# MoE entry reworked: router slot counting on F32R operands in reused buffers, early half of the normalised stream, shorter PE filler, and an earlier weight split in the RG-LRU tail

A Trainium2 kernel in raw Bass, reviewed for correctness before it was run.

## The reference

~~~python
import jax, jax.numpy as jnp
from jax import lax
import numpy as np
D_MODEL = 1024
BATCH = 1
SEQ = 256
DEPTH = 2
CHUNK = 64
N_MIXERS = 2
LRU_WIDTH = D_MODEL
LRU_BLOCKS = 8
LRU_BLOCK = LRU_WIDTH // LRU_BLOCKS
CONV_WIDTH = 4
LRU_C = 8.0
FOX_HEADS = 16
FOX_HEAD_DIM = D_MODEL // FOX_HEADS
Q_BLOCK = 2 * CHUNK
D_FF = 7 * D_MODEL // 2
N_EXPERTS = 8
TOP_K = 2
RMS_EPS = 1e-6
N_LRU = (DEPTH + 1) // 2
N_FOX = DEPTH // 2
N_DENSE = (DEPTH + 1) // 2
N_MOE = DEPTH // 2
kernel_name = "hybrid_rglru_fox_moe_trunk"
def rms_norm(x, g):
    xf = x.astype(jnp.float32)
    y = xf * lax.rsqrt(jnp.mean(xf * xf, axis=-1, keepdims=True) + RMS_EPS)
    return (y * g.astype(jnp.float32)).astype(x.dtype)
def _lin_combine(c1, c2):
    a1, b1 = c1
    a2, b2 = c2
    return a1 * a2, a2 * b1 + b2
def rg_lru_mixer(h, w_in, conv_w, conv_b, w_a, b_a, w_x, b_x, log_lambda, w_out):
    B, S, _ = h.shape
    proj = h @ w_in
    y_branch, x_branch = jnp.split(proj, 2, axis=-1)
    y_branch = jax.nn.gelu(y_branch)
    xc = lax.conv_general_dilated(
        x_branch, conv_w[:, None, :].astype(x_branch.dtype), window_strides=(1,),
        padding=[(CONV_WIDTH - 1, 0)], dimension_numbers=('NWC', 'WIO', 'NWC'),
        feature_group_count=LRU_WIDTH) + conv_b
    xb = xc.reshape(B, S, LRU_BLOCKS, LRU_BLOCK)
    r = jax.nn.sigmoid(jnp.einsum('bshi,hij->bshj', xb, w_a).reshape(B, S, LRU_WIDTH) + b_a)
    gi = jax.nn.sigmoid(jnp.einsum('bshi,hij->bshj', xb, w_x).reshape(B, S, LRU_WIDTH) + b_x)
    log_a = -LRU_C * r.astype(jnp.float32) * jax.nn.softplus(-log_lambda.astype(jnp.float32))
    a = jnp.exp(log_a)
    mult = jnp.sqrt(-jnp.expm1(2.0 * log_a))
    b = mult * (gi * xc).astype(jnp.float32)
    _, hseq = lax.associative_scan(_lin_combine, (a, b), axis=1)
    return (hseq.astype(h.dtype) * y_branch) @ w_out
def fox_mixer(h, w_in, b_f, q_gain, k_gain, w_out):
    B, S, D = h.shape
    proj = h @ w_in
    q, k, v, g, f = jnp.split(proj, [D, 2 * D, 3 * D, 4 * D], axis=-1)
    q = rms_norm(q.reshape(B, S, FOX_HEADS, FOX_HEAD_DIM), q_gain)
    k = rms_norm(k.reshape(B, S, FOX_HEADS, FOX_HEAD_DIM), k_gain)
    v = v.reshape(B, S, FOX_HEADS, FOX_HEAD_DIM)
    log_f = jax.nn.log_sigmoid(f.astype(jnp.float32) + b_f.astype(jnp.float32))
    F = jnp.cumsum(log_f, axis=1).transpose(0, 2, 1)
    qh = q.transpose(0, 2, 1, 3)
    kh = k.transpose(0, 2, 1, 3)
    vh = v.transpose(0, 2, 1, 3)
    nb = S // Q_BLOCK
    q_blocks = qh.reshape(B, FOX_HEADS, nb, Q_BLOCK, FOX_HEAD_DIM).transpose(2, 0, 1, 3, 4)
    F_blocks = F.reshape(B, FOX_HEADS, nb, Q_BLOCK).transpose(2, 0, 1, 3)
    key_pos = jnp.arange(S)
    scale = FOX_HEAD_DIM ** -0.5
    def attend(args):
        qb, Fq, blk = args
        s = jnp.einsum('bhqd,bhkd->bhqk', qb, kh, preferred_element_type=jnp.float32) * scale
        s = s + Fq[..., None] - F[:, :, None, :]
        q_pos = blk * Q_BLOCK + jnp.arange(Q_BLOCK)
        s = jnp.where(key_pos[None, :] <= q_pos[:, None], s, -jnp.inf)
        p = jax.nn.softmax(s, axis=-1)
        return jnp.einsum('bhqk,bhkd->bhqd', p.astype(vh.dtype), vh)
    o = lax.map(attend, (q_blocks, F_blocks, jnp.arange(nb)))
    o = o.transpose(1, 0, 3, 2, 4).reshape(B, S, D)
    o = o * jax.nn.sigmoid(g)
    return o @ w_out
def swiglu(h, w_gate, w_up, w_down):
    return (jax.nn.silu(h @ w_gate) * (h @ w_up)) @ w_down
def moe_swiglu(h, router, w_gate, w_up, w_down):
    B, S, D = h.shape
    t = h.reshape(B * S, D)
    logits = (t @ router).astype(jnp.float32)
    top_v, top_i = lax.top_k(logits, TOP_K)
    w = jax.nn.softmax(top_v, axis=-1)
    combine = jnp.sum(jax.nn.one_hot(top_i, N_EXPERTS, dtype=jnp.float32) * w[..., None], axis=1)
    out = jnp.zeros_like(t)
    for e in range(N_EXPERTS):
        out = out + combine[:, e:e + 1].astype(t.dtype) * swiglu(t, w_gate[e], w_up[e], w_down[e])
    return out.reshape(B, S, D)
def setup_inputs(seed: int = 0) -> dict:
    key = jax.random.key(seed)
    ks = jax.random.split(key, 24)
    f32 = jnp.float32
    nrm = lambda k, shape, s: jax.random.normal(k, shape, f32) * s
    D = D_MODEL
    u = jax.random.uniform(ks[8], (N_LRU, LRU_WIDTH), f32, minval=0.9, maxval=0.999)
    a0 = u ** (1.0 / LRU_C)
    log_lambda = jnp.log(a0) - jnp.log1p(-a0)
    return {
        "x": nrm(ks[0], (BATCH, SEQ, D), 1.0),
        "norm_mix": 1.0 + nrm(ks[1], (DEPTH, D), 0.01),
        "norm_ffn": 1.0 + nrm(ks[2], (DEPTH, D), 0.01),
        "lru_w_in": nrm(ks[3], (N_LRU, D, 2 * LRU_WIDTH), D ** -0.5),
        "lru_conv_w": nrm(ks[4], (N_LRU, CONV_WIDTH, LRU_WIDTH), CONV_WIDTH ** -0.5),
        "lru_conv_b": nrm(ks[5], (N_LRU, LRU_WIDTH), 0.01),
        "lru_w_a": nrm(ks[6], (N_LRU, LRU_BLOCKS, LRU_BLOCK, LRU_BLOCK), LRU_BLOCK ** -0.5),
        "lru_b_a": nrm(ks[7], (N_LRU, LRU_WIDTH), 0.01),
        "lru_w_x": nrm(ks[9], (N_LRU, LRU_BLOCKS, LRU_BLOCK, LRU_BLOCK), LRU_BLOCK ** -0.5),
        "lru_b_x": nrm(ks[10], (N_LRU, LRU_WIDTH), 0.01),
        "lru_log_lambda": log_lambda,
        "lru_w_out": nrm(ks[11], (N_LRU, LRU_WIDTH, D), LRU_WIDTH ** -0.5),
        "fox_w_in": nrm(ks[12], (N_FOX, D, 4 * D + FOX_HEADS), D ** -0.5),
        "fox_b_f": jax.random.uniform(ks[13], (N_FOX, FOX_HEADS), f32, minval=1.0, maxval=6.0),
        "fox_q_gain": 1.0 + nrm(ks[14], (N_FOX, FOX_HEAD_DIM), 0.01),
        "fox_k_gain": 1.0 + nrm(ks[15], (N_FOX, FOX_HEAD_DIM), 0.01),
        "fox_w_out": nrm(ks[16], (N_FOX, D, D), D ** -0.5),
        "ffn_w_gate": nrm(ks[17], (N_DENSE, D, D_FF), D ** -0.5),
        "ffn_w_up": nrm(ks[18], (N_DENSE, D, D_FF), D ** -0.5),
        "ffn_w_down": nrm(ks[19], (N_DENSE, D_FF, D), D_FF ** -0.5),
        "moe_router": nrm(ks[20], (N_MOE, D, N_EXPERTS), D ** -0.5),
        "moe_w_gate": nrm(ks[21], (N_MOE, N_EXPERTS, D, D_FF), D ** -0.5),
        "moe_w_up": nrm(ks[22], (N_MOE, N_EXPERTS, D, D_FF), D ** -0.5),
        "moe_w_down": nrm(ks[23], (N_MOE, N_EXPERTS, D_FF, D), D_FF ** -0.5),
    }
def reference(x, norm_mix, norm_ffn, lru_w_in, lru_conv_w, lru_conv_b, lru_w_a, lru_b_a,
              lru_w_x, lru_b_x, lru_log_lambda, lru_w_out, fox_w_in, fox_b_f, fox_q_gain,
              fox_k_gain, fox_w_out, ffn_w_gate, ffn_w_up, ffn_w_down, moe_router,
              moe_w_gate, moe_w_up, moe_w_down):
    for i in range(DEPTH):
        j = i // 2
        hn = rms_norm(x, norm_mix[i])
        if i % N_MIXERS == 0:
            x = x + rg_lru_mixer(hn, lru_w_in[j], lru_conv_w[j], lru_conv_b[j], lru_w_a[j],
                                 lru_b_a[j], lru_w_x[j], lru_b_x[j], lru_log_lambda[j], lru_w_out[j])
        else:
            x = x + fox_mixer(hn, fox_w_in[j], fox_b_f[j], fox_q_gain[j], fox_k_gain[j], fox_w_out[j])
        hn = rms_norm(x, norm_ffn[i])
        if i % 2 == 0:
            x = x + swiglu(hn, ffn_w_gate[j], ffn_w_up[j], ffn_w_down[j])
        else:
            x = x + moe_swiglu(hn, moe_router[j], moe_w_gate[j], moe_w_up[j], moe_w_down[j])
    return x
_drawn_inputs = setup_inputs
def setup_inputs(seed=0):
    import zlib
    import numpy as np
    out = dict(_drawn_inputs(seed))
    spreads = {}
    factors = {'lru_b_a': 8.0, 'lru_b_x': 4.031, 'fox_q_gain': 4.012, 'fox_k_gain': 4.042}
    for name, (base, spread) in spreads.items():
        noise = np.random.default_rng([zlib.crc32(name.encode()), seed]).standard_normal(out[name].shape)
        drawn = base * np.exp(spread * noise) if base else spread * noise
        out[name] = __import__('jax').numpy.asarray(drawn.astype(out[name].dtype))
    for name, factor in factors.items():
        out[name] = (out[name] * factor).astype(out[name].dtype)
    return out
~~~

## The kernel before

This version passed the check below.

Parts that the change does not touch are left out, as marked.

~~~python
from contextlib import ExitStack
import concourse.bass as bass
from concourse import mybir
P = 128
D = 1024
KT = D // P
T = 256
TT = T // P
F = 3584
CW = 512
UK = 4
FC = F // CW
H = 16
HD = D // H
E = 8
CONV = 4
LRU_C = 8.0
EPS = 1e-6
NEG = -1e30
BIG = 3e38
HR = 4
LR = 3
RR = 6
FFN_UNITS = FC * 6
N_IN = 8
N_FFN = N_IN + 4
N_FOX = N_FFN + FFN_UNITS
N_FOXOUT = N_FOX + 16
N_MOE = N_FOXOUT + 4
EARLY = (N_MOE + FFN_UNITS - RR - 2, N_MOE + FFN_UNITS - RR - 1)
# ... lines 31 to 34 left out
ALU = mybir.AluOpType
ACT = mybir.ActivationFunctionType
AX_X = mybir.AxisListType.X
# ... lines 38 to 41 left out
PAIRS = 4
PAIR_W = [2 * CW, 2 * CW, 2 * CW, CW]
PAIR_U = [w // CW * 2 for w in PAIR_W]
# ... lines 45 to 65 left out
TABLES = {"H": group_table(1), "HL": group_table(2)}
# ... lines 67 to 84 left out
FIRST_H = Group("H", N_MOE, 0)
SECOND_H = Group("H", N_MOE + FFN_UNITS, 1)
PAIRS_M = N_MOE + 2 * FFN_UNITS
LOOPS, LOOPS_MAX = 2, 7
NC = 4 + 2 * (LOOPS_MAX + 1)
# ... lines 90 to 96 left out
def hybrid_trunk(nc, x, norm_mix, norm_ffn, lru_w_in, lru_conv_w, lru_conv_b, lru_w_a, lru_b_a, lru_w_x, lru_b_x,
                 lru_log_lambda, lru_w_out, fox_w_in, fox_b_f, fox_q_gain, fox_k_gain, fox_w_out, ffn_w_gate,
                 ffn_w_up, ffn_w_down, moe_router, moe_w_gate, moe_w_up, moe_w_down, out):
    with ExitStack() as ctx:
        def sem(name):
            return ctx.enter_context(nc.semaphore(name))
        def sb(name, shape, dt=F32, where=None):
            return (where or ctx).enter_context(nc.sbuf_tensor(name, shape, dt))
        ps = ctx.enter_context(nc.psum_tensor("ps", [P, 8, CW], F32))
# ... lines 106 to 108 left out
        X = sb("X", [P, TT, D])
# ... lines 110 to 136 left out
        PAR_CONVW, PAR_CONVB, PAR_BA, PAR_BX, PAR_LAM, PAR_MIX, PAR_FFN = 0, 32, 40, 48, 56, 64, 80
        GAIN = [PAR_MIX, PAR_FFN, PAR_MIX + KT, PAR_FFN + KT]
# ... lines 139 to 169 left out
        with ExitStack() as a3:
# ... lines 171 to 175 left out
            V = sb("V", [P, TT, D], where=a3)
            pT = sb("pT", [P, 2, 4, P], where=a3)
        with ExitStack() as a4:
# ... lines 179 to 183 left out
            sb("aT_home", [P, 4 * D], where=a4)
            hn_hi = sb("hn_hi", [P, TT, D], F32R, where=a4)
            hn_lo = sb("hn_lo", [P, TT, D], F32R, where=a4)
            with ExitStack() as g4:
                gb = sb("gb", [P, D], where=g4)
            gt = sb("gt", [P, 2 * CW], where=a4)
            with ExitStack() as l4:
                gl = sb("gl", [P, 2 * CW], where=l4)
            gl_r = sb("gl_r", [P, 2 * CW], F32R, where=a4)
            S = sb("S", [P, TT, 2 * P], F32R, where=a4)
            ST = sb("ST", [P, 2, T], F32R, where=a4)
            tk = sb("tk", [P, 12, TT, E], where=a4)
            with ExitStack() as e4:
                early_b = sb("early_b", [P, UK * CW], where=e4)
            aTl = sb("aTl", [P, 2, 2 * UK, P], F32R, where=a4)
            tv = sb("tv", [P, 8, TT], where=a4)
            srt = sb("srt", [P, 2, E], where=a4)
            order = sb("order", [P, E, E], where=a4)
            vals = sb("vals", [P, 6, E], where=a4)
            prod = sb("prod", [P, 6, E, E], where=a4)
            ranked = sb("ranked", [P, 6, E], where=a4)
            tab = sb("tab", [P, 5, NC], where=a4)
            cols = sb("cols", [P, 2 * TT, 2], where=a4)
            weight = sb("weight", [P, 2], where=a4)
        probs = [rows3[:, i * 12 * P:(i + 1) * 12 * P].rearrange("p (a k) -> p a k", k=P) for i in range(2)]
        qf = xpad[:, :, 0:T]
        early = [rows3[:, 0:UK * CW], early_b[:]]
        hTf_hi, hTf_lo = (h[:].rearrange("p k t -> p (k t)") for h in (hT_hi, hT_lo))
        xg_hi, xg_lo = (h[:, 0:D].rearrange("p (k s) -> p k s", s=P) for h in (hTf_hi, hTf_lo))
        y_hi = (hTf_hi[:, D:2 * D], yl_hi[:])
        y_lo = (hTf_lo[:, D:2 * D], yl_lo[:])
        gl_lo = gl_r[HD:P]
        O_BANKS = (4, 5, 6, 7)
        X_BANKS = (1, 4)
        T_BANK0 = (0, 4, 0, 0)
        LEFT, RIGHT = range(UK), range(UK, KT)
        T_BANK = {"H": (2, 2), "HL": (0, 4)}
        landed = [sem(f"landed{i}") for i in range(RR)]
        hi_done = sem("hi_done")
        lo_done = sem("lo_done")
        used = sem("used")
        x_in, par_in, wax_in, small_in, gb_in = (sem(s) for s in ("x_in", "par_in", "wax_in", "small_in", "gb_in"))
        consts, pow_done, gx_done = sem("consts"), sem("pow_done"), sem("gx_done")
        par_T, xn_T, gate_r, gate_i, f_mm, f_cum, f_T, qk_T, scored, probs_T, pv_done, o_T, routed, slotted = (
            sem(s) for s in ("par_T", "xn_T", "gate_r", "gate_i", "f_mm", "f_cum", "f_T", "qk_T", "scored",
                             "probs_T", "pv_done", "o_T", "routed", "slotted"))
        sumsq, h_hi, lam_exp, small_hi, xp_in, gelu, sig_r, sig_i, a_exp, th_done, mult_done, z_hi = (
            sem(s) for s in ("sumsq", "h_hi", "lam_exp", "small_hi", "xp_in", "gelu", "sig_r", "sig_i", "a_exp",
                             "th_done", "mult_done", "z_hi"))
        f_silu, f_ahi, squared, f_exp, fT_hi_done, qk_done, v_done, g_sig, exped, pT_done, o_hi, w_exp, hn_hi_done = (
            sem(s) for s in ("f_silu", "f_ahi", "squared", "f_exp", "fT_hi_done", "qk_done", "v_done", "g_sig",
                             "exped", "pT_done", "o_hi", "w_exp", "hn_hi_done"))
# ... lines 236 to 353 left out
        def _(pool):
            pool.memset(ident[:], 0.0).then_inc(consts, 1)
            pool.memset(upper[:], 1.0).then_inc(consts, 1)
            pool.memset(mask[:], 0.0).then_inc(consts, 1)
            pool.memset(ones[:], 1.0).then_inc(consts, 1)
            pool.memset(mhalf[:], -0.5).then_inc(consts, 1)
            pool.iota(iota[:], [[1, P]], base=1, channel_multiplier=0,
# ... lines 361 to 369 left out
            def rms_pow(r):
                pool.wait_ge(ms_done, r + 1)
                pool.tensor_tensor(rstd[:, 2 * r:2 * r + 2], ms[:, 2 * r:2 * r + 2], mhalf[:, 0:2],
                                   ALU.pow).then_inc(pow_done, 1)
            rms_pow(0)
            pool.dma_start(wf[:], fox_w_in[0][:, 4 * D:4 * D + H].rearrange("(k p) h -> p k h", p=P)
# ... lines 376 to 384 left out
            for cc in range(4):
                pool.wait_ge(ssq_done, 2 * cc + 2)
                pool.tensor_tensor(ssq[:, 2], ssq[:, 1], mhalf[:], ALU.pow).then_inc(pow_done, 1)
                pool.wait_ge(pow_done, 3 + 2 * cc + 1)
                pool.tensor_tensor(ssq[:, 2].rearrange("p (t h) -> p t h", t=TT),
                                   ssq[:, 2].rearrange("p (t h) -> p t h", t=TT),
                                   rstd[:, 4:6].unsqueeze(2).to_broadcast([P, TT, 8]), ALU.mult).then_inc(pow_done, 1)
            pool.wait_ge(o_T, 4)
            pool.dma_start(gb[:], norm_ffn[1].partition_broadcast(P)).then_inc(gb_in, 16)
            pool.wait_ge(x_done, 6)
            pool.memset(tab[:], 0.0).then_inc(zeros, 1)
# ... lines 396 to 399 left out
        def _(act):
            nxt = [1]
            def hi_to(n, group=None):
                first = 0 if group is None else group.m0
                last = N_MOE + LR - 1 if group is None else first + group.jobs * FFN_UNITS - 1
                while first + nxt[0] <= min(first + n, last):
# ... lines 406 to 414 left out
                    if m >= HR:
                        act.wait_ge(used, (group or FIRST_H).units(m - HR + 1 - (group or FIRST_H).m0))
                    nc.scalar.activation(whi[:, m % HR], src, ACT.Copy).then_inc(hi_done, 1)
                    nxt[0] += 1
            def squares(r):
# ... lines 420 to 427 left out
            def transposed_hi(r, ks=range(KT)):
                for k in ks:
                    act.wait_ge(xn_T, 4 * r + k // 2 + 1)
                    nc.scalar.activation(hT_hi[:, k], ps[:, T_BANK0[r] + k // 2, (k % 2) * T:(k % 2 + 1) * T], ACT.Copy,
                                         scale=par[:, GAIN[r] + k:GAIN[r] + k + 1]).then_inc(h_hi, 1)
            for load in par_loads[0:4]:
                act.dma_start(*load).then_inc(par_in, 16)
            act.wait_ge(x_in, 32)
            squares(0)
            act.wait_ge(pow_done, 1)
            nc.scalar.activation(xn[:, 1], X[:, 1], ACT.Copy, scale=rstd[:, 1:2]).then_inc(xn_act, 1)
            act.wait_ge(par_done, 1)
            for k in LEFT:
                act.wait_ge(xn_T, k // 2 + 1)
                nc.scalar.activation(h_f[:, k], ps[:, k // 2, (k % 2) * T:(k % 2 + 1) * T], ACT.Copy,
                                     scale=par[:, GAIN[0] + k:GAIN[0] + k + 1]).then_inc(h_f_done, 1)
            transposed_hi(0, RIGHT)
            hi_to(1)
# ... lines 446 to 449 left out
            for ch in range(2):
                hi_to(2 * ch + 3)
                act.wait_ge(used, 2 * ch + 2)
                for i in range(2):
                    bank = 4 + 2 * ch + i
                    nc.scalar.activation(xpad[:, 4 * ch + 2 * i:4 * ch + 2 * i + 2, CONV - 1:],
                                         ps[:, bank].rearrange("p (c t) -> p c t", t=T), ACT.Copy).then_inc(xp_in, 1)
            def gates(ch):
                for ready, done, dst, half, bank0 in ((gate_r, sig_r, rg, 0, 4), (gate_i, sig_i, gi, KT, 6)):
# ... lines 459 to 471 left out
            def z_to_hi(g):
                act.wait_ge(z_done, g + 1)
                act.wait_ge(used, 7 + g)
                nc.scalar.activation(hT_hi[:, 4 * g:4 * g + 4], yb[:, 4 * g:4 * g + 4], ACT.Copy).then_inc(z_hi, 1)
            hi_to(6)
            act.wait_ge(lam_done, 2)
# ... lines 478 to 496 left out
            act.wait_ge(small_in, 16 * 7)
            nc.scalar.activation(wf2[:, :, 0:H], wf[:], ACT.Copy).then_inc(small_hi, 1)
            nc.scalar.activation(rw2[:, :, 0:E], rw[:], ACT.Copy).then_inc(small_hi, 1)
            hi_to(N_FFN)
            transposed_hi(1, LEFT)
# ... lines 502 to 505 left out
            transposed_hi(1, RIGHT)
            act.wait_ge(pow_done, 2)
            for c in range(FC):
                hi_to(N_FFN + base(c) + (4 if c else 5))
# ... lines 510 to 512 left out
                for t in range(TT):
                    nc.scalar.activation(sil[:, t], ps[:, t], ACT.Silu, scale=rstd[:, 2 + t:3 + t]).then_inc(f_silu, 1)
                hi_to(N_FFN + base(c) + 7)
                act.wait_ge(ff_T, c + 1)
                nc.scalar.activation(fT_hi[:, c % 2].rearrange("p c t -> p (c t)"),
                                     ps[:, 2:4].rearrange("p b n -> p (b n)"), ACT.Copy).then_inc(f_ahi, 1)
            hi_to(N_FOX + 1)
            transposed_hi(2, LEFT)
# ... lines 521 to 524 left out
            for cc in range(5):
# ... lines 526 to 539 left out
                if 1 <= cc <= 4:
# ... lines 541 to 544 left out
                    nc.scalar.activation(dst.rearrange("p c t -> p (c t)"),
                                         ps[:, 2 * q:2 * q + 2].rearrange("p b n -> p (b n)"), ACT.Copy,
                                         scale=qkg[:, q // 2:q // 2 + 1]).then_inc(qk_done, 1)
                if cc == 4:
                    for t in range(TT):
                        nc.scalar.activation(V[:, t, 0:CW], ps[:, bank + t], ACT.Copy,
                                             scale=rstd[:, 4 + t:5 + t]).then_inc(v_done, 1)
                if cc == 2:
                    act.wait_ge(f_T, 1)
                    nc.scalar.activation(nFT[0:H, :], ps[0:H, 0, 0:T], ACT.Copy).then_inc(fT_hi_done, 1)
            def exps_first(i):
                a = 3 * (1 - i % 2)
# ... lines 557 to 568 left out
            def probs_hi(*rounds):
                for r in rounds:
# ... lines 571 to 573 left out
                    nc.scalar.activation(pT[:, r % 2].rearrange("p a k -> p (a k)"),
                                         ps[:, 3 * (1 - r // 3 % 2) + r % 3], ACT.Copy).then_inc(pT_done, 1)
            def late_values_hi():
                act.wait_ge(used, N_FOX + 14)
# ... lines 578 to 585 left out
            def outputs_T_hi(*rounds):
                for r in rounds:
                    act.wait_ge(o_T, r + 1)
                    nc.scalar.activation(oT_hi[:, 2 * r:2 * r + 2].rearrange("p k t -> p (k t)"), ps[:, O_BANKS[r]],
                                         ACT.Copy).then_inc(o_hi, 1)
            hi_to(N_FOX + 12)
            exps_first(0)
# ... lines 593 to 605 left out
            exps_second(2)
            hi_to(N_FOXOUT)
            probs_hi(6)
            exps_first(3)
            probs_hi(7)
            late_values_hi()
            exps_second(3)
            probs_hi(8)
            hi_to(N_FOXOUT + 1)
            probs_hi(9, 10)
            outputs_T_hi(0, 1)
            probs_hi(11)
            hi_to(N_FOXOUT + 2)
            gate_sigmoid(1)
            hi_to(N_FOXOUT + 3)
            outputs_T_hi(2, 3)
            hi_to(N_MOE + 1)
            transposed_hi(3, LEFT)
            stream_squares(3, 0)
            transposed_hi(3, RIGHT)
            stream_squares(3, 1)
            hi_to(N_MOE + 2)
            for t in range(TT):
                act.wait_ge(hn_done, t + 1)
                nc.scalar.activation(hn_hi[:, t], hn[:, t], ACT.Copy).then_inc(hn_hi_done, 1)
            def both(bank, n=2 * CW):
                return ps[:, bank:bank + 2].rearrange("p b n -> p (b n)")[:, 0:n]
            def pair_view():
                return ps[:, 4:8].rearrange("p b n -> p (b n)").rearrange("p (k c) -> p k c", c=2 * P)
            def gathered_hi(group):
                act.wait_ge(m_gat, group.nth(1, 2))
                if group.jobs == 1:
                    nc.scalar.activation(xg_hi[:].rearrange("p k s -> p (k s)"), both(4), ACT.Copy).then_inc(m_xh, 1)
                else:
                    nc.scalar.activation(xg_hi[:], pair_view()[:, :, 0:P], ACT.Copy)
                    nc.scalar.activation(xl[:, :, 0:HD], pair_view()[:, :, P:P + HD], ACT.Copy).then_inc(m_xh, 1)
            def gathered_lo(group):
                act.wait_ge(m_gat, group.nth(2, 2))
                if group.jobs == 1:
                    nc.scalar.activation(xg_lo[:].rearrange("p k s -> p (k s)"), both(6), ACT.Copy).then_inc(m_xl, 1)
                else:
                    nc.scalar.activation(xg_lo[:], pair_view()[:, :, 0:P], ACT.Copy)
                    nc.scalar.activation(xl[:, :, HD:P], pair_view()[:, :, P:P + HD], ACT.Copy).then_inc(m_xl, 1)
            def y_to_hi(job, done, weighed):
                act.wait_ge(used, done)
                act.wait_ge(m_ST, weighed)
                nc.scalar.activation(y_hi[job], both(2 * job), ACT.Copy, scale=weight[:, job:job + 1]
                                     ).then_inc(m_yhi, 1)
            def silu(group, p):
                act.wait_ge(used, group.units(group.unit("G", 0, p, -1) + 1))
                nc.scalar.activation(gt[:, 0:PAIR_W[p]], both(4, PAIR_W[p]), ACT.Silu).then_inc(m_silu, 1)
            def act_T_hi(group, p):
                bank = T_BANK[group.kinds][p > 0]
                act.wait_ge(m_T, group.nth(p + 1, PAIRS))
                nc.scalar.activation(aT_hi[:, p % 2].rearrange("p a s -> p (a s)")[:, 0:PAIR_W[p]],
                                     both(bank, PAIR_W[p]), ACT.Copy).then_inc(m_thi, 1)
            def light_copy(group, kind, p):
                act.wait_ge(used, group.units(group.unit(kind, 1, p, -1) + 1))
# ... lines 664 to 766 left out
        def _(pe):
# ... lines 768 to 830 left out
            def lru_gates(ch):
                for g, (bank0, done, read) in enumerate(((4, gate_r, sig_r), (6, gate_i, sig_i))):
                    for i in range(4):
# ... lines 834 to 838 left out
                        mm(ps[:, bank0 + i // 2, (i % 2) * T:(i % 2 + 1) * T], wax[:, g, c], xc[:, c],
                           start=i % 2 == 0, stop=True, skip_group_check=True).then_inc(done, 1)
            pe.wait_ge(par_done, 1)
            landed_unit(4)
# ... lines 843 to 925 left out
            for cc in range(5):
# ... lines 927 to 942 left out
                if cc == 2:
# ... lines 944 to 946 left out
                    mm(ps[:, 7, 64 + H:64 + 2 * H], upper[:], fx[:, 7, 1], start=False, stop=True,
                       skip_group_check=True).then_inc(f_cum, 1)
                if 1 <= cc <= 4:
                    qk_transposes(cc - 1)
# ... lines 951 to 1080 left out
            out_unit(2)
            def keep_busy(count):
                for n in range(count):
                    mm(ps[:, 4 + n % 2], ident_r[:], hT_hi[:, 0:2].rearrange("p k t -> p (k t)"), start=True,
                       stop=True)
            def router(ks):
                for k in ks:
                    pe.wait_ge(h_lo, 24 + k + 1)
                    for t in range(TT):
                        hi, lo = of_hT(k, t)
                        for n, a in enumerate((hi, lo)):
                            ins = mm(ps[:, 7, t * 2 * E:(t + 1) * 2 * E], a, rw2[:, k],
                                     start=t == 0 and k == 0 and n == 0, stop=k == KT - 1 and n == 1,
                                     skip_group_check=True)
                return ins
            out_unit(3, 0, 1)
            stream_transposes(3, 0)
            out_unit(3, 2, 3)
            router(LEFT)
            stream_transposes(3, 1)
            keep_busy(3)
            router(RIGHT).then_inc(routed, 1)
            keep_busy(8)
            pe.wait_ge(picked, 1)
            sel = tk[:, 9]
            mm(ps[:, 7, 32:32 + E], upper[:], sel[:, 0], start=True, stop=True, skip_group_check=True)
            mm(ps[:, 7, 40:40 + E], ones[:], sel[:, 0], start=False, stop=False, skip_group_check=True)
            mm(ps[:, 7, 40:40 + E], upper[:], sel[:, 1], start=False, stop=True, skip_group_check=True)
            mm(ps[:, 7, 64:64 + E], ones[:], sel[:, 0], start=False, stop=False, skip_group_check=True)
            mm(ps[:, 7, 64:64 + E], ones[:], sel[:, 1], start=False, stop=True,
               skip_group_check=True).then_inc(slotted, 1)
            keep_busy(9)
            def gather(group, part):
                pe.wait_ge(m_S, group.nth(1))
                h, wide = (hn_hi, hn_lo)[part], group.jobs * P
                per = CW // wide
                for k in range(KT):
                    bank = 4 + k // per + (2 * part if group.jobs == 1 else 0)
                    for t in range(TT):
                        ins = mm(ps[:, bank, k % per * wide:(k % per + 1) * wide], h[:, t, k * P:(k + 1) * P],
                                 S[:, t, 0:wide], start=k % per == 0 and t == 0, stop=t == 1, skip_group_check=True)
                ins.then_inc(m_gat, 1)
            def scatter(jobs, j):
                for t in range(TT):
                    for job in jobs:
                        for q, y in enumerate((y_hi[job], y_lo[job])):
                            ins = mm(ps[:, 2 * j + t], ST[:, job, t * P:(t + 1) * P], y[:, j * CW:(j + 1) * CW],
                                     start=job == jobs[0] and q == 0, stop=job == jobs[-1] and q == 1)
                ins.then_inc(m_scat[j], 1)
            def selection_transposes(group):
                for job in range(group.jobs):
                    for t in range(TT):
                        mm(ps[:, 0, job * T + t * P:job * T + (t + 1) * P], S[:, t, job * P:(job + 1) * P],
                           ident_r[:], start=job == 0 and t == 0, stop=True, skip_group_check=True)
                for job in range(group.jobs):
                    for t in range(TT):
                        ins = mm(ps[:, 1, 2 * job:2 * job + 2], S[:, t, job * P:(job + 1) * P].bitcast(F32),
                                 cols[:, TT + t], start=job == 0 and t == 0, stop=t == 1, skip_group_check=True)
                ins.then_inc(m_TS, 1)
            def act_transposes(group, p):
# ... lines 1141 to 1254 left out
            def pair(group, following):
# ... lines 1256 to 1315 left out
                else:
                    last_unit(group, PAIRS - 1, 1)
            pe.wait_ge(hn_hi_done, 2)
            gather(FIRST_H, 0)
            pe.wait_ge(hn_lo_done, 2)
            gather(FIRST_H, 1)
            single(FIRST_H, SECOND_H)
# ... lines 1323 to 1341 left out
        def _(dve):
# ... lines 1343 to 1348 left out
            def lo_to(n, group=None):
                first = 0 if group is None else group.m0
                last = N_MOE + LR - 1 if group is None else first + group.jobs * FFN_UNITS - 1
                while first + nxt[0] <= min(first + n, last):
# ... lines 1353 to 1358 left out
                    nc.vector.tensor_tensor(wlo[:, m % LR], src, whi[:, m % HR].bitcast(F32),
                                            ALU.subtract).then_inc(lo_done, 1)
                    nxt[0] += 1
            def mean_squares(r):
# ... lines 1363 to 1401 left out
            nc.vector.memset(xpad[:, :, 0:CONV - 1], 0.0).then_inc(edges, 1)
            dve.wait_ge(pow_done, 1)
            nc.vector.tensor_scalar(xn[:, 0], X[:, 0], rstd[:, 0:1], None, ALU.mult).then_inc(xn_done, 1)
            dve.wait_ge(par_T, 1)
            nc.vector.tensor_copy(par[:], ps[:, 7, 0:96]).then_inc(par_done, 1)
# ... lines 1407 to 1442 left out
            def z_to_lo(g):
                cs = slice(4 * g, 4 * g + 4)
                dve.wait_ge(z_hi, g + 1)
                nc.vector.tensor_tensor(hT_lo[:, cs], yb[:, cs], hT_hi[:, cs].bitcast(F32), ALU.subtract
                                        ).then_inc(z_lo, 1)
            for g in range(2):
                q = qf[:, 4 * g:4 * g + 4]
                dve.wait_ge(sig_i, 4 * g + 4)
                nc.vector.scalar_tensor_tensor(out=gi[:, 4 * g:4 * g + 4], in0=gi[:, 4 * g:4 * g + 4], scalar=1.0,
                                               in1=xc[:, 4 * g:4 * g + 4], op0=ALU.add, op1=ALU.mult
                                               ).then_inc(gx_done, 1)
                dve.wait_ge(a_exp, 4 * g + 4)
                link(nc.vector.tensor_tensor(q, av[:, 4 * g:4 * g + 4], av[:, 4 * g:4 * g + 4], ALU.mult))
                dve.wait_ge(th_done, 4 * g + 4)
                nc.vector.scalar_tensor_tensor(out=q, in0=q, scalar=1.0, in1=rg[:, 4 * g:4 * g + 4], op0=ALU.add,
                                               op1=ALU.mult).then_inc(m2_done, 1)
                if g == 0:
                    lo_to(7)
            for g in range(2):
                cs = slice(4 * g, 4 * g + 4)
                dve.wait_ge(mult_done, g + 1)
                dve.wait_ge(gx_done, g + 1)
                link(nc.vector.tensor_tensor(gi[:, cs], qf[:, cs], gi[:, cs], ALU.mult))
                for c in range(4 * g, 4 * g + 4):
                    ins = nc.vector.tensor_tensor_scan(xc[:, c], av[:, c], gi[:, c], 0.0, ALU.mult, ALU.add)
                link(ins)
                dve.wait_ge(gelu, g + 1)
                nc.vector.tensor_tensor(yb[:, cs], xc[:, cs], yb[:, cs], ALU.mult).then_inc(z_done, 1)
                if g == 0:
                    lo_to(8)
                    z_to_lo(0)
            lo_to(9)
            z_to_lo(1)
            dve.wait_ge(consts, 10)
            nc.vector.tensor_copy(ident_r[:], ident[:]).then_inc(const_r, 1)
            nc.vector.tensor_tensor(head_row[:], ident[:, 0:H], ident[:, 32:32 + H], ALU.add).then_inc(const_r, 1)
            nc.vector.tensor_copy(mask_r[:], mask[:]).then_inc(const_r, 1)
            nc.vector.tensor_copy(shift[HD:P, 0:HD], ident[HD:P, HD:P]).then_inc(const_r, 1)
            nc.vector.tensor_copy(shift[HD:P, HD:P], ident[HD:P, 0:HD]).then_inc(const_r, 1)
            nc.vector.tensor_copy(iota2[:].rearrange("p (q s) -> p q s", q=2),
                                  iota[:, 0:HD].unsqueeze(1).to_broadcast([P, 2, HD])).then_inc(const_r, 1)
            dve.wait_ge(small_in, 16 * 7)
            nc.vector.tensor_scalar(qkg[:, 0:1], qkg[:, 0:1], float(HD) ** -0.5, None, ALU.mult).then_inc(qkg_done, 1)
            for j in range(2):
                lo_to(N_IN + j + 4)
# ... lines 1488 to 1500 left out
            transposed_lo(1, RIGHT)
            dve.wait_ge(pow_done, 2)
            for c in range(FC):
                lo_to(N_FFN + base(c) + 5)
# ... lines 1505 to 1524 left out
            stream_mean_squares(2, 1)
            dve.wait_ge(pow_done, 3)
            link(nc.vector.tensor_tensor(rms2, rstd[:, 4:6], rstd[:, 4:6], ALU.mult))
            link(nc.vector.tensor_scalar(rms2, rms2, 1.0 / HD, None, ALU.mult))
            for cc in range(5):
# ... lines 1530 to 1561 left out
                if cc < 4:
                    dve.wait_ge(pow_done, 3 + 2 * cc + 2)
                    nc.vector.tensor_tensor(xn[:, cc % 2].rearrange("p (h d) -> p h d", d=HD),
                                            ps[:, bank:bank + 2].rearrange("p b (h d) -> p (b h) d", d=HD),
# ... lines 1566 to 1572 left out
                if cc == 2:
                    dve.wait_ge(fT_hi_done, 1)
                    nc.vector.tensor_tensor(nFT[32:32 + H, :], ps[0:H, 0, 0:T], nFT[0:H, :].bitcast(F32),
                                            ALU.subtract).then_inc(fT_lo_done, 1)
            def row_max_first(i):
                a = 3 * (1 - i % 2)
# ... lines 1579 to 1601 left out
            def outputs_T_lo(*rounds):
                for r in rounds:
                    dve.wait_ge(o_hi, r + 1)
                    nc.vector.tensor_tensor(oT_lo[:, 2 * r:2 * r + 2].rearrange("p k t -> p (k t)"), ps[:, O_BANKS[r]],
                                            oT_hi[:, 2 * r:2 * r + 2].rearrange("p k t -> p (k t)").bitcast(F32),
                                            ALU.subtract).then_inc(o_lo, 1)
            row_max_first(0)
            row_max_second(0)
# ... lines 1610 to 1618 left out
            row_max_first(3)
            row_max_second(3)
            lo_to(N_FOXOUT)
            outputs_T_lo(0, 1)
            lo_to(N_FOXOUT + 1)
            outputs(2)
            outputs(3)
            lo_to(N_FOXOUT + 3)
            outputs_T_lo(2, 3)
            for j in range(2):
                lo_to(N_MOE + j)
                dve.wait_ge(used, N_FOXOUT + j + 3)
                add_to_x(X_BANKS[j], j)
                if j == 0:
                    lo_to(N_MOE + 1)
                    transposed_lo(3, LEFT)
                    stream_mean_squares(3, 0)
            rank = tk[:, 1]
            for t in range(TT):
                ins = nc.vector.tensor_scalar(rank[:, t], iota[:, 0:E], -1.0, float(E + 1), ALU.mult, ALU.add)
            link(ins)
            link(nc.vector.tensor_tensor(order[:], iota[:, 0:E].unsqueeze(2).to_broadcast([P, E, E]),
                                         iota[:, 0:E].unsqueeze(1).to_broadcast([P, E, E]), ALU.is_gt))
            transposed_lo(3, RIGHT)
            stream_mean_squares(3, 1)
            def bc(a):
                return a.unsqueeze(2).to_broadcast([P, TT, E])
            dve.wait_ge(routed, 1)
            halves = ps[:, 7, 0:TT * 2 * E].rearrange("p (t h e) -> p t h e", t=TT, h=2)
            logits = tk[:, 0]
            link(nc.vector.tensor_copy(tk[:, 10], halves[:, :, 0]))
            link(nc.vector.tensor_tensor(logits, halves[:, :, 1], tk[:, 10], ALU.add))
            def theirs(a):
                return a.unsqueeze(2).to_broadcast([P, TT, E, E])
            def own(a):
                return a.unsqueeze(3).to_broadcast([P, TT, E, E])
            above, level = prod[:, 0:TT], prod[:, TT:2 * TT]
            nc.vector.tensor_tensor(level, theirs(logits), own(logits), ALU.is_equal)
            link(nc.vector.tensor_tensor(above, theirs(logits), own(logits), ALU.is_gt))
            link(nc.vector.tensor_tensor(level, level, order[:].unsqueeze(1).to_broadcast([P, TT, E, E]), ALU.mult))
            link(nc.vector.tensor_tensor(above, above, level, ALU.add))
            link(nc.vector.tensor_reduce(tk[:, 2].rearrange("p t e -> p (t e)"),
                                         above.rearrange("p t e f -> p (t e) f"), AX_X, ALU.add))
            nc.vector.tensor_scalar(tk[:, 9], tk[:, 2], 1.5, None, ALU.is_lt).then_inc(picked, 1)
            nc.vector.tensor_scalar(tk[:, 3], tk[:, 2], 0.0, None, ALU.is_equal)
            nc.vector.tensor_scalar(tk[:, 6], tk[:, 2], 1.0, None, ALU.is_equal)
            dve.wait_ge(pow_done, 12)
            dve.wait_ge(gb_in, 16)
            for t in range(TT):
                nc.vector.scalar_tensor_tensor(out=hn[:, t], in0=X[:, t], scalar=rstd[:, 6 + t:7 + t], in1=gb[:],
                                               op0=ALU.mult, op1=ALU.mult).then_inc(hn_done, 1)
            dve.wait_ge(slotted, 1)
            link(nc.vector.tensor_tensor(vals[:, 0:2], ps[:, 7, 32:48].rearrange("p (t e) -> p t e", e=E), tk[:, 9],
                                         ALU.mult))
            for t in range(TT):
                ins = nc.vector.tensor_scalar(S[:, t, 0:P], iota[:], vals[:, t, 0:1], None, ALU.is_equal)
            ins.then_inc(m_S, 1)
            nc.vector.tensor_copy(vals[:, 5], ps[:, 7, 64:64 + E])
            nc.vector.tensor_scalar(vals[:, 4], iota[:, 0:E], -1.0, None, ALU.add)
            nc.vector.scalar_tensor_tensor(out=srt[:, 0], in0=ps[:, 7, 64:64 + E], scalar=float(E), in1=rank[:, 0],
                                           op0=ALU.mult, op1=ALU.add)
            for t in range(TT):
                dve.wait_ge(hn_hi_done, t + 1)
                nc.vector.tensor_tensor(hn_lo[:, t], hn[:, t], hn_hi[:, t].bitcast(F32), ALU.subtract
                                        ).then_inc(hn_lo_done, 1)
            link(nc.vector.scalar_tensor_tensor(out=tk[:, 4], in0=tk[:, 3], scalar=-BIG, in1=logits, op0=ALU.mult,
                                                op1=ALU.add))
            nc.vector.tensor_reduce(tv[:, 0], logits, AX_X, ALU.max)
            link(nc.vector.tensor_reduce(tv[:, 1], tk[:, 4], AX_X, ALU.max))
            link(nc.vector.tensor_tensor(tv[:, 2], tv[:, 1], tv[:, 0], ALU.subtract))
            nc.vector.tensor_tensor(tv[:, 2], tv[:, 2], rstd[:, 6:8], ALU.mult).then_inc(w_diff, 1)
            lo_to(N_MOE + 2)
            dve.wait_ge(w_exp, 1)
            link(nc.vector.tensor_scalar(tv[:, 4], tv[:, 3], 1.0, None, ALU.add))
            link(nc.vector.reciprocal(tv[:, 5], tv[:, 4]))
            link(nc.vector.tensor_tensor(tv[:, 6], tv[:, 3], tv[:, 5], ALU.mult))
            link(nc.vector.tensor_tensor(tk[:, 7], tk[:, 3], bc(tv[:, 5]), ALU.mult))
            link(nc.vector.tensor_tensor(tk[:, 8], tk[:, 6], bc(tv[:, 6]), ALU.mult))
            nc.vector.tensor_tensor(vals[:, 2:4], tk[:, 7], tk[:, 8], ALU.add)
            link(nc.vector.memset(srt[:, 0, 0:1], BIG))
            nc.vector.tensor_copy(cols[:, TT:2 * TT, 0:1], vals[:, 2:4, 0:1])
            nc.vector.memset(cols[:, TT:2 * TT, 1:2], 0.0).then_inc(m_col, 1)
            def rank_experts():
                link(nc.vector.tensor_tensor(order[:], srt[:, 0].unsqueeze(1).to_broadcast([P, E, E]),
                                             srt[:, 0].unsqueeze(2).to_broadcast([P, E, E]), ALU.is_ge))
                link(nc.vector.tensor_reduce(srt[:, 1], order[:], AX_X, ALU.add))
# ... lines 1705 to 1751 left out
            def act_T_lo(group, p):
                n, bank = PAIR_W[p], T_BANK[group.kinds][p > 0]
                dve.wait_ge(m_thi, group.nth(p + 1, PAIRS))
                nc.vector.tensor_tensor(aT_lo[:, p % 2].rearrange("p a s -> p (a s)")[:, 0:n], both(bank, n),
                                        aT_hi[:, p % 2].rearrange("p a s -> p (a s)")[:, 0:n].bitcast(F32),
                                        ALU.subtract).then_inc(m_tlo, 1)
            def light_product(group, p):
                n = PAIR_W[p]
# ... lines 1760 to 1764 left out
            def light_T_lo(group, p):
                n = PAIR_W[p] // P
                dve.wait_ge(l_thi, group.light(p + 1, PAIRS))
                nc.vector.tensor_tensor(aTl[:, p % 2, 0:n, HD:P],
                                        both(6 if p else 2).rearrange("p (a s) -> p a s", s=P)[:, 0:n, 0:HD],
                                        aTl[:, p % 2, 0:n, 0:HD].bitcast(F32), ALU.subtract).then_inc(l_tlo, 1)
            def finished(group, following):
                lo_to(group.jobs * FFN_UNITS - 1, group)
# ... lines 1773 to 1855 left out
_INS = ['x', 'norm_mix', 'norm_ffn', 'lru_w_in', 'lru_conv_w', 'lru_conv_b', 'lru_w_a', 'lru_b_a', 'lru_w_x',
        'lru_b_x', 'lru_log_lambda', 'lru_w_out', 'fox_w_in', 'fox_b_f', 'fox_q_gain', 'fox_k_gain', 'fox_w_out',
        'ffn_w_gate', 'ffn_w_up', 'ffn_w_down', 'moe_router', 'moe_w_gate', 'moe_w_up', 'moe_w_down']
_OUTS = [((1, T, D), 'float32')]
def kernel(**inputs):
# ... lines 1861 to 1866 left out
    for name in _INS:
        a = _np.ascontiguousarray(inputs[name])
        arrays[f"in_{name}_dram"] = a
        args.append(nc.dram_tensor(f"in_{name}_dram", a.shape, _mybir.dt.from_np(a.dtype), kind="ExternalInput").ap())
    for i, (shape, dtype) in enumerate(_OUTS):
        dt = _mybir.dt.from_np(_np.dtype(dtype))
        args.append(nc.dram_tensor(f"out_{i}_dram", shape, dt, kind="ExternalOutput").ap())
# ... lines 1874 to 1877 left out
~~~

## The change

The change shortens the critical path between the router logits and the first expert gather. The slot-counting matmuls move from fp32 to F32R by copying `upper` and `ones` into the finished attention mask and writing the selection into the finished `wf2`, so less `keep_busy` filler is needed. The gain product for token tile 0 is formed before the RMS factor is known, and that factor is applied later inside the hi/lo split. In the RG-LRU tail, weight unit 9 is split before the second group of scans, so PE gets it sooner.

~~~diff
--- before.py
+++ after.py
@@ -204,8 +204,10 @@
             ranked = sb("ranked", [P, 6, E], where=a4)
             tab = sb("tab", [P, 5, NC], where=a4)
             cols = sb("cols", [P, 2 * TT, 2], where=a4)
             weight = sb("weight", [P, 2], where=a4)
+        upper_r, ones_r = mask_r[:, 0:P], mask_r[:, P:T]
+        sel_r = wf2[:, 0, 0:TT * E].rearrange("p (t e) -> p t e", t=TT)
         probs = [rows3[:, i * 12 * P:(i + 1) * 12 * P].rearrange("p (a k) -> p a k", k=P) for i in range(2)]
         qf = xpad[:, :, 0:T]
         early = [rows3[:, 0:UK * CW], early_b[:]]
         hTf_hi, hTf_lo = (h[:].rearrange("p k t -> p (k t)") for h in (hT_hi, hT_lo))
@@ -623,12 +625,14 @@
             transposed_hi(3, LEFT)
             stream_squares(3, 0)
             transposed_hi(3, RIGHT)
             stream_squares(3, 1)
+            act.wait_ge(hn_done, 1)
+            act.wait_ge(pow_done, 12)
+            nc.scalar.activation(hn_hi[:, 0], hn[:, 0], ACT.Copy, scale=rstd[:, 6:7]).then_inc(hn_hi_done, 1)
+            act.wait_ge(hn_done, 2)
+            nc.scalar.activation(hn_hi[:, 1], hn[:, 1], ACT.Copy).then_inc(hn_hi_done, 1)
             hi_to(N_MOE + 2)
-            for t in range(TT):
-                act.wait_ge(hn_done, t + 1)
-                nc.scalar.activation(hn_hi[:, t], hn[:, t], ACT.Copy).then_inc(hn_hi_done, 1)
             def both(bank, n=2 * CW):
                 return ps[:, bank:bank + 2].rearrange("p b n -> p (b n)")[:, 0:n]
             def pair_view():
                 return ps[:, 4:8].rearrange("p b n -> p (b n)").rearrange("p (k c) -> p k c", c=2 * P)
@@ -1099,18 +1103,17 @@
             router(LEFT)
             stream_transposes(3, 1)
             keep_busy(3)
             router(RIGHT).then_inc(routed, 1)
-            keep_busy(8)
+            keep_busy(4)
             pe.wait_ge(picked, 1)
-            sel = tk[:, 9]
-            mm(ps[:, 7, 32:32 + E], upper[:], sel[:, 0], start=True, stop=True, skip_group_check=True)
-            mm(ps[:, 7, 40:40 + E], ones[:], sel[:, 0], start=False, stop=False, skip_group_check=True)
-            mm(ps[:, 7, 40:40 + E], upper[:], sel[:, 1], start=False, stop=True, skip_group_check=True)
-            mm(ps[:, 7, 64:64 + E], ones[:], sel[:, 0], start=False, stop=False, skip_group_check=True)
-            mm(ps[:, 7, 64:64 + E], ones[:], sel[:, 1], start=False, stop=True,
+            mm(ps[:, 7, 32:32 + E], upper_r, sel_r[:, 0], start=True, stop=True, skip_group_check=True)
+            mm(ps[:, 7, 40:40 + E], ones_r, sel_r[:, 0], start=False, stop=False, skip_group_check=True)
+            mm(ps[:, 7, 40:40 + E], upper_r, sel_r[:, 1], start=False, stop=True, skip_group_check=True)
+            mm(ps[:, 7, 64:64 + E], ones_r, sel_r[:, 0], start=False, stop=False, skip_group_check=True)
+            mm(ps[:, 7, 64:64 + E], ones_r, sel_r[:, 1], start=False, stop=True,
                skip_group_check=True).then_inc(slotted, 1)
-            keep_busy(9)
+            keep_busy(3)
             def gather(group, part):
                 pe.wait_ge(m_S, group.nth(1))
                 h, wide = (hn_hi, hn_lo)[part], group.jobs * P
                 per = CW // wide
@@ -1462,8 +1465,10 @@
                 cs = slice(4 * g, 4 * g + 4)
                 dve.wait_ge(mult_done, g + 1)
                 dve.wait_ge(gx_done, g + 1)
                 link(nc.vector.tensor_tensor(gi[:, cs], qf[:, cs], gi[:, cs], ALU.mult))
+                if g == 1:
+                    lo_to(9)
                 for c in range(4 * g, 4 * g + 4):
                     ins = nc.vector.tensor_tensor_scan(xc[:, c], av[:, c], gi[:, c], 0.0, ALU.mult, ALU.add)
                 link(ins)
                 dve.wait_ge(gelu, g + 1)
@@ -1636,8 +1641,12 @@
             rank = tk[:, 1]
             for t in range(TT):
                 ins = nc.vector.tensor_scalar(rank[:, t], iota[:, 0:E], -1.0, float(E + 1), ALU.mult, ALU.add)
             link(ins)
+            nc.vector.tensor_copy(upper_r, upper[:])
+            nc.vector.tensor_copy(ones_r, ones[:])
+            dve.wait_ge(gb_in, 16)
+            nc.vector.tensor_tensor(hn[:, 0], X[:, 0], gb[:], ALU.mult).then_inc(hn_done, 1)
             link(nc.vector.tensor_tensor(order[:], iota[:, 0:E].unsqueeze(2).to_broadcast([P, E, E]),
                                          iota[:, 0:E].unsqueeze(1).to_broadcast([P, E, E]), ALU.is_gt))
             transposed_lo(3, RIGHT)
             stream_mean_squares(3, 1)
@@ -1658,16 +1667,15 @@
             link(nc.vector.tensor_tensor(level, level, order[:].unsqueeze(1).to_broadcast([P, TT, E, E]), ALU.mult))
             link(nc.vector.tensor_tensor(above, above, level, ALU.add))
             link(nc.vector.tensor_reduce(tk[:, 2].rearrange("p t e -> p (t e)"),
                                          above.rearrange("p t e f -> p (t e) f"), AX_X, ALU.add))
-            nc.vector.tensor_scalar(tk[:, 9], tk[:, 2], 1.5, None, ALU.is_lt).then_inc(picked, 1)
+            nc.vector.tensor_scalar(sel_r, tk[:, 2], 1.5, None, ALU.is_lt).then_inc(picked, 1)
+            nc.vector.tensor_scalar(tk[:, 9], tk[:, 2], 1.5, None, ALU.is_lt)
             nc.vector.tensor_scalar(tk[:, 3], tk[:, 2], 0.0, None, ALU.is_equal)
             nc.vector.tensor_scalar(tk[:, 6], tk[:, 2], 1.0, None, ALU.is_equal)
             dve.wait_ge(pow_done, 12)
-            dve.wait_ge(gb_in, 16)
-            for t in range(TT):
-                nc.vector.scalar_tensor_tensor(out=hn[:, t], in0=X[:, t], scalar=rstd[:, 6 + t:7 + t], in1=gb[:],
-                                               op0=ALU.mult, op1=ALU.mult).then_inc(hn_done, 1)
+            nc.vector.scalar_tensor_tensor(out=hn[:, 1], in0=X[:, 1], scalar=rstd[:, 7:8], in1=gb[:],
+                                           op0=ALU.mult, op1=ALU.mult).then_inc(hn_done, 1)
             dve.wait_ge(slotted, 1)
             link(nc.vector.tensor_tensor(vals[:, 0:2], ps[:, 7, 32:48].rearrange("p (t e) -> p t e", e=E), tk[:, 9],
                                          ALU.mult))
             for t in range(TT):
@@ -1676,12 +1684,15 @@
             nc.vector.tensor_copy(vals[:, 5], ps[:, 7, 64:64 + E])
             nc.vector.tensor_scalar(vals[:, 4], iota[:, 0:E], -1.0, None, ALU.add)
             nc.vector.scalar_tensor_tensor(out=srt[:, 0], in0=ps[:, 7, 64:64 + E], scalar=float(E), in1=rank[:, 0],
                                            op0=ALU.mult, op1=ALU.add)
-            for t in range(TT):
-                dve.wait_ge(hn_hi_done, t + 1)
-                nc.vector.tensor_tensor(hn_lo[:, t], hn[:, t], hn_hi[:, t].bitcast(F32), ALU.subtract
-                                        ).then_inc(hn_lo_done, 1)
+            dve.wait_ge(hn_hi_done, 1)
+            nc.vector.scalar_tensor_tensor(out=hn_lo[:, 0], in0=hn[:, 0], scalar=rstd[:, 6:7],
+                                           in1=hn_hi[:, 0].bitcast(F32), op0=ALU.mult, op1=ALU.subtract
+                                           ).then_inc(hn_lo_done, 1)
+            dve.wait_ge(hn_hi_done, 2)
+            nc.vector.tensor_tensor(hn_lo[:, 1], hn[:, 1], hn_hi[:, 1].bitcast(F32), ALU.subtract
+                                    ).then_inc(hn_lo_done, 1)
             link(nc.vector.scalar_tensor_tensor(out=tk[:, 4], in0=tk[:, 3], scalar=-BIG, in1=logits, op0=ALU.mult,
                                                 op1=ALU.add))
             nc.vector.tensor_reduce(tv[:, 0], logits, AX_X, ALU.max)
             link(nc.vector.tensor_reduce(tv[:, 1], tk[:, 4], AX_X, ALU.max))
~~~

## The check

The check is the build for the chip, then a run in the instruction-level simulator with its race detector on. The run must end, and the outputs must be finite and agree with the reference within bounds. The ways it can end:

A. it passes
B. a data race: two accesses to the same memory (SBUF, PSUM or DRAM) that nothing orders, a PSUM bank conflict among them
C. a semaphore race: a wait that different increments can meet, or an increment or clear that is not ordered with a wait and can change what the wait sees
D. deadlock or hang: instructions wait on each other for ever, whether the build finds the cycle, the simulator stops, or the run times out
E. NaN or inf turns up in an output or on the way
F. wrong values: finite, but they differ from the reference by more than the check allows
G. a read of memory that was never written or still holds another tile's data, or an access out of bounds
H. the build refuses the kernel: no space, an operand or instruction that the hardware rules do not allow, or a check of the builder such as low-precision accumulation
I. the chip stops the program with an error

## The review, before the run

**Selection mask `tk[:, 9]` (highest risk).**
- Before the change, the write of `tk[:, 9]` itself carried `.then_inc(picked, 1)`. PE waited on `picked` and later incremented `slotted`. DVE waited on `slotted` and then read `tk[:, 9]` into `vals[:, 0:2]`. That round trip through PE also ordered DVE's own write before its read.
- Now `picked` sits on the `sel_r` write, and `tk[:, 9]` is written one instruction later with no increment.
- The DVE order is: `sel_r` (picked), `tk[:, 9]`, `tk[:, 3]`, `tk[:, 6]`, wait `pow_done` 12, `hn[:, 1]` (hn_done = 2), wait `slotted` 1, read `tk[:, 9]`.
- `slotted` follows only from `picked`, which precedes the write. `pow_done` 12 comes from Pool's fourth `rms_pow`, which follows an earlier DVE increment.
- `hn_done` = 2 would cover the write, but it returns only through ACT as `hn_hi_done`, and DVE waits on that after the read. No `link` lies between.
- This is a same-engine read-after-write with no semaphore path. The Trainium skill's VectorE page says the DRAIN is not a data-visibility fence and that such a pair needs a semaphore.
- Three intervening ops probably make the value right on silicon, but they add no semaphore edge. The existing code links such pairs even across another op: `level`, then `link(above)`, then the read of `level`.
- A `link` on the write, or reading `sel_r.bitcast(F32)`, would close it.

**`tk[:, 3]` and `tk[:, 6]`.** These are also unlinked, but the later `link` on `vals[:, 0:2]` and the `hn_hi_done` waits precede their reads. Safe.

**`mask_r` as `upper_r`/`ones_r`.** The attention matmuls that read it precede the last output unit on PE. DVE has waited on `used` N_FOXOUT+4 before overwriting it. The copies precede `link(order)` and `picked`, so PE sees them. The allocation is not shown; width T and lifetime into this phase are assumed.

**`sel_r` in `wf2`.** It takes 16 columns of row 0, whose copy target `wf2[:, :, 0:H]` already spans H = 16. The forget-gate reads are long finished. Its writer produces F32R and its input `tk[:, 2]` is linked. The 0/1 operands and counts up to 256 are exact.

**PSUM bank 7.** The flags are unchanged: one `start=True`, then disjoint columns. The logits are read before `picked`. `keep_busy` stays in banks 4 and 5, so shorter counts remove no ordering.

**`hn[:, 0]` early.**
- X is final after both `add_to_x` calls, and `link(ins)` on `rank` covers them.
- `gb_in` is waited first.
- ACT waits `hn_done` 1 and `pow_done` 12 before scaling by `rstd[:, 6:7]`. `pow_done` counts 3 + 8 + 1 = 12, so that factor is ready.
- The storage of `hn` is not shown. If ACT's square scratch shares it, the earlier write would collide.

**`hn_hi`/`hn_lo`.** There are two increments each, and PE still waits for 2. `hn_lo[:, 0]` is `hn*rstd - hn_hi`, matching ACT's scaled copy. The only numerical change is the order of multiplication.

**ACT reordering.** `hi_to(N_MOE + 2)` now follows both `hn_hi` copies. DVE reaches `hn_done` 2 without unit N_MOE+2, since its `lo_to(N_MOE + 2)` comes after `w_diff`. No cycle.

**`lo_to(9)` before the second scans.** It needs the hi part of unit 9 from ACT and, with LR = 3, the release of unit 6. It would deadlock only if ACT splits unit 9 after `z_to_hi(1)`, which waits for `z_done` 2. That part of ACT is not shown. Splitting it earlier is the natural order, so this is a residual risk.

The least trusted place is the unsignalled `tk[:, 9]` write and its read after `slotted`.

A 17%, B 68%, C 1%, D 5%, E 1%, F 3%, G 2%, H 3%, I 0%

Forecast: B.

## The result

The version failed with a data race.

~~~text
RaceCondition: Single-core race (core 0)
READ(tk) without proper synchronization with prior op WRITE(tk) which is DVE instruction #329, but this READ is only synchronized with DVE instructions through #328.
Prior Instruction I-12693 : DVE TensorScalarPtr out=[dt.float32@tk_set+144:[[192, 128], [1, 16]]] in=[dt.float32@tk_set+32:[[192, 128], [1, 16]], 1.5] op0=AluOpType.is_lt reverse0=False op1=AluOpType.bypass reverse1=False apply_transpose=False is_tensor_scalar_addr=False is_scalar_tensor_tensor=False is_tensor_tensor_scan=False negate_second_output=False 
Current Instruction I-12699 : DVE TensorTensor wait:S[slotted]>=1 out=[dt.float32@vals_set:[[48, 128], [1, 16]]] in=[dt.float32@ps_set+3616:[[4096, 128], [1, 16]], dt.float32@tk_set+144:[[192, 128], [1, 16]]] op=AluOpType.mult  update:S[chain]++1
~~~

## The repair

A later version passed the same check. Against the failing version:

~~~diff
--- before.py
+++ after.py
@@ -1669,18 +1669,19 @@
             link(nc.vector.tensor_reduce(tk[:, 2].rearrange("p t e -> p (t e)"),
                                          above.rearrange("p t e f -> p (t e) f"), AX_X, ALU.add))
             nc.vector.tensor_scalar(sel_r, tk[:, 2], 1.5, None, ALU.is_lt).then_inc(picked, 1)
             nc.vector.tensor_scalar(tk[:, 9], tk[:, 2], 1.5, None, ALU.is_lt)
             nc.vector.tensor_scalar(tk[:, 3], tk[:, 2], 0.0, None, ALU.is_equal)
             nc.vector.tensor_scalar(tk[:, 6], tk[:, 2], 1.0, None, ALU.is_equal)
             dve.wait_ge(pow_done, 12)
             nc.vector.scalar_tensor_tensor(out=hn[:, 1], in0=X[:, 1], scalar=rstd[:, 7:8], in1=gb[:],
                                            op0=ALU.mult, op1=ALU.mult).then_inc(hn_done, 1)
+            dve.wait_ge(hn_done, 2)
             dve.wait_ge(slotted, 1)
             link(nc.vector.tensor_tensor(vals[:, 0:2], ps[:, 7, 32:48].rearrange("p (t e) -> p t e", e=E), tk[:, 9],
                                          ALU.mult))
             for t in range(TT):
                 ins = nc.vector.tensor_scalar(S[:, t, 0:P], iota[:], vals[:, t, 0:1], None, ALU.is_equal)
             ins.then_inc(m_S, 1)
             nc.vector.tensor_copy(vals[:, 5], ps[:, 7, 64:64 + E])
             nc.vector.tensor_scalar(vals[:, 4], iota[:, 0:E], -1.0, None, ALU.add)
             nc.vector.scalar_tensor_tensor(out=srt[:, 0], in0=ps[:, 7, 64:64 + E], scalar=float(E), in1=rank[:, 0],
~~~

## Why

**The fault.** The change splits one selection write into two:

`nc.vector.tensor_scalar(sel_r, tk[:, 2], 1.5, None, ALU.is_lt).then_inc(picked, 1)`
`nc.vector.tensor_scalar(tk[:, 9], tk[:, 2], 1.5, None, ALU.is_lt)`

Before the change, the `tk[:, 9]` write carried the increment of `picked`. PE waits on `picked`, runs the counting matmuls and increments `slotted`. DVE waits on `slotted` and then reads `tk[:, 9]`. That trip through PE told DVE that its own `tk[:, 9]` write had completed.

After the change, PE needs only `sel_r`, so `picked` moved to the `sel_r` write. DVE itself still reads `tk[:, 9]` in the product into `vals[:, 0:2]`. The write of `tk[:, 9]` now comes after the increment, has none of its own and is not wrapped in `link`.

**The message.** `tk` has 12 × TT × E = 192 values per partition, so `tk[:, 9]` starts at 9 × 16 = 144 and `tk[:, 2]` at 32. The prior instruction reads `tk_set+32`, compares with 1.5 and writes `tk_set+144`, so it is the new `tk[:, 9]` line. The current instruction waits on `slotted`, reads `ps_set+3616` (7 × 512 + 32, the bank 7 counts) and `tk_set+144`, and writes `vals_set`.

The write is DVE #329, and the read is synchronised only through #328. Instruction #328 is not printed. It fits the `sel_r` write, which stands directly before in DVE order and reaches the read through `picked` and `slotted`.

**Other waits.** `dve.wait_ge(pow_done, 12)` does not help. The `pow_done` increment depends on a `ms_done` count from mean-square work placed before the router logits. The write of `hn[:, 1]` increments `hn_done` after #329, but in the failing version DVE does not wait on that increment before the read. Its indirect wait, `hn_hi_done`, comes after the read.

**The repair.** The only new line is `dve.wait_ge(hn_done, 2)`, placed before the wait on `slotted`. The two increments of `hn_done` come from the `hn[:, 0]` and `hn[:, 1]` writes, both on DVE, so a value of 2 means that the later one has completed. That instruction follows #329 in the same in-order queue, so the wait covers the write of `tk[:, 9]`. The increment it needs is issued earlier on the same engine, so the wait cannot deadlock.

This is a real ordering edge on instruction completion, so it removes the race and does not merely quiet the check. The wait also covers `tk[:, 3]` and `tk[:, 6]`, whose first reads come later and already stand behind the `hn_hi_done` waits. The other lines of the hunk are context.

The F32R operands in `mask_r` and `wf2`, the early `hn[:, 0]`, the shorter `keep_busy` runs and the moved `lo_to(9)` all remain in the version that passed. None of them caused this failure.

**Not settled.** No run shows the values that the failing version would have produced. A `link` on the `tk[:, 9]` write, or reading the selection through `sel_r`, would supply an edge by the same reasoning; both are not run.

## On a chip

Probably no harm in this form, though nothing guarantees it. The Trainium skill's VectorE page measured stale reads between consecutive DVE operations with no semaphore and found that one intervening DVE operation removes them; here two small operations and one over 1024 columns intervene, and DVE also waits for PE. No chip run of this kernel is shown.

## The review in hindsight

The forecast and the cause were both right. The deciding step was to ask which DVE instruction each awaited increment really covers: "`slotted` follows only from `picked`, which precedes the write." The review then closed the two other paths, `pow_done` 12 and `hn_done` 2 through ACT, and found no `link` in between.

It did not let the three intervening operations count as ordering, although it granted that they probably make the value right on silicon. Its remark that `hn_done` = 2 would cover the write names the semaphore that the repair waits on directly. The other changed items that it cleared stayed in place in the version that passed. For `tk[:, 3]` and `tk[:, 6]` that run is no separate evidence, since the new wait covers their writes too.

## What to carry to other kernels

When an increment moves from one write to another, list every later read that relied on it, reads by the writing engine included. A round trip through another engine orders an engine's own writes only up to the instruction that carries the increment; a write placed after it is not covered by that trip. For each write and later read by the same compute engine, check that a `link`, or a wait (direct or through another engine) on the completion of that write or of a later compute instruction in the engine's in-order queue, or an explicit drain, stands before the read. Program order and intervening operations did not satisfy the race detector here.
